# A change to a kernel

A Trainium2 kernel in Tile. Each change is traced through the code before it is run; then its result is given, and at the end why.

## The inputs

From the reference program:

~~~python
D_MODEL = 1024
BATCH = 1
SEQ = 1024
DEPTH = 1
D_CONV = D_MODEL
CONV_A_WIDTH = 3
GDN_HEADS = D_MODEL // 128
HEAD_K = 128
HEAD_V = 128
KEY_DIM = GDN_HEADS * HEAD_K
VAL_DIM = GDN_HEADS * HEAD_V
CONV_QKV_WIDTH = 5
N_DIR = 2
CHUNK = 64
NORM_EPS = 1e-6
L2_EPS = 1e-6
SPLITS = (D_CONV, D_CONV, D_CONV, D_CONV,
          KEY_DIM, KEY_DIM, VAL_DIM, VAL_DIM,
          N_DIR * GDN_HEADS, N_DIR * GDN_HEADS,
          D_MODEL, D_MODEL)
N_IN = sum(SPLITS)
kernel_name = "hybrid_conv_gdn_bidir_adaln"
_drawn_inputs = setup_inputs
def setup_inputs(seed: int = 0) -> dict:
    key = jax.random.key(seed)
    ks = jax.random.split(key, 16)
    f32 = jnp.float32
    x = jax.random.normal(ks[0], (BATCH, SEQ, D_MODEL), f32)
    c = jax.random.normal(ks[1], (BATCH, D_MODEL), f32)
    w_ada = jax.random.normal(ks[2], (DEPTH, D_MODEL, 3 * D_MODEL), f32) * D_MODEL ** -0.5
    b_ada = jax.random.normal(ks[3], (DEPTH, 3 * D_MODEL), f32) * 0.02
    norm_w = 1.0 + 0.01 * jax.random.normal(ks[4], (DEPTH, D_MODEL), f32)
    w_in = jax.random.normal(ks[5], (DEPTH, D_MODEL, N_IN), f32) * D_MODEL ** -0.5
    conv_a_w = jax.random.normal(ks[6], (DEPTH, CONV_A_WIDTH, D_CONV), f32) * CONV_A_WIDTH ** -0.5
    conv_qkv_w = jax.random.normal(ks[7], (DEPTH, CONV_QKV_WIDTH, 2 * KEY_DIM + VAL_DIM), f32) * CONV_QKV_WIDTH ** -0.5
    a_log = jnp.log(jax.random.uniform(ks[8], (DEPTH, N_DIR, GDN_HEADS), f32, 1.0, 16.0))
    dt = jnp.exp(jax.random.uniform(ks[9], (DEPTH, N_DIR, GDN_HEADS), f32,
                                    float(np.log(1e-3)), float(np.log(1e-1))))
    dt_bias = dt + jnp.log(-jnp.expm1(-dt))
    gdn_norm_w = 1.0 + 0.01 * jax.random.normal(ks[10], (DEPTH, HEAD_V), f32)
    w_pa = jax.random.normal(ks[11], (DEPTH, D_CONV, D_MODEL), f32) * D_CONV ** -0.5
    w_pb = jax.random.normal(ks[12], (DEPTH, VAL_DIM, D_MODEL), f32) * VAL_DIM ** -0.5
    w_o = jax.random.normal(ks[13], (DEPTH, D_MODEL, D_MODEL), f32) * D_MODEL ** -0.5
    final_norm_w = 1.0 + 0.01 * jax.random.normal(ks[14], (D_MODEL,), f32)
    return {"x": x, "c": c, "w_ada": w_ada, "b_ada": b_ada, "norm_w": norm_w, "w_in": w_in,
            "conv_a_w": conv_a_w, "conv_qkv_w": conv_qkv_w, "a_log": a_log, "dt_bias": dt_bias,
            "gdn_norm_w": gdn_norm_w, "w_pa": w_pa, "w_pb": w_pb, "w_o": w_o,
            "final_norm_w": final_norm_w}
def setup_inputs(seed=0):
    import zlib
    import numpy as np
    out = dict(_drawn_inputs(seed))
    spreads = {}
    factors = {'norm_w': 5.217, 'gdn_norm_w': 64.0, 'final_norm_w': 33.173, 'a_log': 8.0, 'dt_bias': 8.0}
    for name, (base, spread) in spreads.items():
        noise = np.random.default_rng([zlib.crc32(name.encode()), seed]).standard_normal(out[name].shape)
        drawn = base * np.exp(spread * noise) if base else spread * noise
        out[name] = __import__('jax').numpy.asarray(drawn.astype(out[name].dtype))
    for name, factor in factors.items():
        out[name] = (out[name] * factor).astype(out[name].dtype)
    return out
~~~

## The kernel

This version passes the check below. Parts that the changes do not touch are left out, as marked.

~~~python
from contextlib import ExitStack, contextmanager
import concourse.bass as bass
import concourse.tile as tile
from concourse import mybir
from concourse._compat import with_exitstack
from concourse.masks import make_identity
F32 = mybir.dt.float32
F32R = mybir.dt.float32r
AF = mybir.ActivationFunctionType
ALU = mybir.AluOpType
PSUM = bass.MemoryType.PSUM
DRAM = bass.MemoryType.DRAM
P = 128
T = 1024
KT = 8
# ... lines 16 to 26 stand in the diff
SPLIT = 2
XS = 'apvapvav'
EV = 'vvva'
LW = "gg"
ADA = (0, 1)
LO_POOL = (2, 5)
KORDER = (0, 2, 4, 6, 1, 3, 5, 7)
class Op:
    def __init__(self, engine, issue, cost, extra, table, prio, seq):
        self.engine, self.issue, self.cost, self.extra, self.table = engine, issue, cost, extra, table
        self.key, self.ready, self.left, self.after = (prio, seq), 0.0, 0, []
class Slot:
    def __init__(self):
        self.read, self.write, self.fill = {}, {}, {}
        self.reads, self.writes, self.fills = [], [], []
class Scheduler:
    WINDOW = 3.413
    def __init__(self, pe):
        self.pe, self.t, self.prio, self.seq = pe, 0.0, 2, 0
        self.where, self.count, self.slots = {}, {}, {}
        self.free, self.queue, self.table, self.waiting = {}, {}, None, 0
        self.done, self.held, self.busy = set(), set(), {}
    @contextmanager
    def priority(self, n):
        before, self.prio = self.prio, n
# ... lines 52 to 57 left out
    def clock(self, columns):
        tick = int(self.t / self.WINDOW)
        self.busy[tick] = self.busy.get(tick, 0) + columns
        return 2400.0 if self.busy.get(tick - 1, 0) > 3060 else 1200.0
    def next_slot(self, pool, tag, bufs):
        return id(pool), tag, self.count.get((id(pool), tag), 0) % bufs
    def place(self, ap, pool, tag, bufs):
        self.where[ap.tensor.name] = self.next_slot(pool, tag, bufs)
        self.count[id(pool), tag] = self.count.get((id(pool), tag), 0) + 1
        return ap
    def parts(self, ap):
        name = ap.tensor.name
        slot = self.where.get(name, name)
# ... lines 71 to 103 left out
    def issue(self, op, at):
# ... lines 105 to 109 left out
        for s in op.reads:
            s.reads.remove(op)
            s.read[op.engine] = max(s.read.get(op.engine, 0.0), end)
        for s in op.writes:
            if op.fill:
                s.fills.remove(op)
                s.fill[op.engine] = max(s.fill.get(op.engine, 0.0), end)
            else:
                s.writes.remove(op)
                s.write[op.engine] = max(s.write.get(op.engine, 0.0), end)
# ... lines 120 to 138 left out
    def ready(self, what, *a):
        if what == "need":
# ... lines 141 to 152 left out
    def step(self, stream):
# ... lines 154 to 163 left out
        elif what == "mark":
# ... lines 165 to 181 left out
    def run(self, streams):
        live = [[g, next(g)] for g in streams]
        while live or self.waiting:
            again = True
            while again:
                again = False
                for s in list(live):
                    while s[1][0] in ("need", "tile", "free", "mark") and self.ready(*s[1]) is not None:
                        again = True
                        if not self.step(s):
                            live.remove(s)
                            break
            best = pick = engine = None
            for e, ops in self.queue.items():
                if ops:
                    at = max(self.free.get(e, 0.0), min(op.ready for op in ops))
                    if best is None or at < best:
                        best, engine = at, e
            first = None
            for s in live:
                r = self.ready(*s[1])
                if r is not None and (first is None or r < first):
                    first, pick = r, s
                    if r <= self.t:
                        break
            if pick is not None and (engine is None or max(self.t, first) < best):
                self.t = max(self.t, first)
                if not self.step(pick):
                    live.remove(pick)
            else:
                assert engine is not None, "streams wait for each other"
                op = min((op for op in self.queue[engine] if op.ready <= best), key=lambda op: op.key)
                self.queue[engine].remove(op)
                self.issue(op, best)
class Engine:
    def __init__(self, sched, name, engine):
        self._sched, self._name, self._engine = sched, name, engine
# ... lines 219 to 228 left out
    def __getattr__(self, op):
        real = getattr(self._engine, op)
        def call(*args, **kw):
# ... lines 232 to 235 left out
            table = next((x for x in args if x in (AF.Silu, AF.Exp, AF.Sigmoid)), None) if self._name == "act" else None
# ... lines 237 to 240 left out
def block(ctx: ExitStack, tc: tile.TileContext, x, cT, wada, wadag, badaT, nwT, win, wab, cva, cvq,
          alog, dtb, gnw, wpa, wpb, wo, fnw, out, dbg=None):
    nc = tc.nc
    sched = Scheduler(nc.tensor)
    V, S, G, Q = (Engine(sched, n, e) for n, e in (("dve", nc.vector), ("act", nc.scalar), ("pool", nc.gpsimd),
                                                   ("dma", nc.sync)))
    def pool(name, bufs, **kw):
        return ctx.enter_context(tc.tile_pool(name=name, bufs=bufs, **kw))
# ... lines 249 to 251 left out
    pg = pool("pg", 2, space=PSUM)
    pc = pool("pc", 2, space=PSUM)
    po = pool("po", 2, space=PSUM)
# ... lines 255 to 257 left out
    G.memset(neg_half, -0.5)
    pos_half = cp.tile([P, 16], F32, name="pos_half")
    G.memset(pos_half, 0.5)
# ... lines 261 to 267 left out
    G.memset(one, 1.0)
# ... lines 269 to 275 left out
    def ch(c, w=P):
        return slice(w * c, w * c + w)
# ... lines 278 to 281 left out
    def get(pl, name, *deps):
        return "bank", pl, name, deps
    def free(ps):
        return "free", ps
    def tile_of(pl, shape, tag, name, bufs, dtype=F32):
        return "tile", pl, shape, tag, name, bufs, dtype
    def urgent():
        return sched.priority(0)
# ... lines 290 to 296 left out
    def product_of(name, half, pl=pp):
        ps = yield get(pl, f"pp_{name}_{half}", weights[name][0])
# ... lines 299 to 301 left out
    def load_weights(pl, src, name, tag="w", spare=None):
        hi = yield tile_of(pl, [P, KT * P], f"{tag}hi", f"wh_{name}", 2, F32R)
        lo = yield tile_of(pl, [P, KT * P], f"{tag}lo", f"wl_{name}", 2, F32R)
        for q in range(2):
            if spare is None:
                raw = yield tile_of(wp, [P, 512], "wraw", f"wr_{name}_{q}", 2)
# ... lines 308 to 311 left out
            with sched.priority(1):
                Q.dma_start(raw, src[:, ch(q, 512)])
                S.activation(hi[:, ch(q, 512)], raw, AF.Copy)
                (G if LW[q] == "g" else V).tensor_tensor(lo[:, ch(q, 512)], raw, hi[:, ch(q, 512)].bitcast(F32), ALU.subtract)
        weights[name] = hi, lo
        yield "mark", ("w", name)
    def loader(i=0, n=None):
        while n is None or i < n:
            yield "need", ("want", i)
# ... lines 321 to 324 left out
    def want(src, name):
        wanted.append(None if src is None else (src, name))
        return "mark", ("want", len(wanted) - 1)
    ctx.enter_context(tc.manual_schedule(engines={nc.tensor.engine}))
    gc_ = ctx.enter_context(tc.tile_pool(name="gc", bufs=1))
# ... lines 330 to 333 left out
    def staged(tag, name, dtype=F32):
        return tile_of(hp, [P, T], tag, name, 1, dtype)
    others = {e.engine for e in (nc.vector, nc.scalar, nc.gpsimd, nc.sync)}
    wctx = ctx.enter_context(ExitStack())
    wp = wctx.enter_context(tc.tile_pool(name="wp", bufs=2))
    gctx = ctx.enter_context(ExitStack())
    gctx.enter_context(tc.manual_schedule(engines=others))
    maskF = gc_.tile([P, P], F32, name="maskF")
    maskB = gc_.tile([P, P], F32, name="maskB")
    G.memset(maskF, 0.0)
    G.memset(maskB, 0.0)
    G.affine_select(out=maskF, in_=maskF, pattern=[[1, P]], compare_op=ALU.is_ge, fill=NEG,
                    base=0, channel_multiplier=-1)
    G.affine_select(out=maskB, in_=maskB, pattern=[[-1, P]], compare_op=ALU.is_ge, fill=NEG,
                    base=0, channel_multiplier=1)
    masks = (maskF, maskB)
    xpads = [gc_.tile([P, T + 4], F32, name=f"xpad{i}") for i in range(2)]
    for xp in xpads:
        G.memset(xp[:, 0:2], 0.0)
        G.memset(xp[:, T + 2 : T + 4], 0.0)
    gcm = gc_.tile([P, 16, NC], F32, name="gcm")
# ... lines 355 to 360 stand in the diff
        nw_t = st.tile([P, KT], F32, name="nw_t")
        alog_t = st.tile([P, 16], F32, name="alog_t")
        dtb_t = st.tile([P, 16], F32, name="dtb_t")
        with urgent():
            Q.dma_start(cT_t, cT)
            S.activation(sc_t, cT_t, AF.Silu)
        ones = st.tile([P, P], F32, name="ones")
        G.memset(ones, 1.0)
        triF = st.tile([P, P], F32, name="triF")
        triB = st.tile([P, P], F32, name="triB")
        G.affine_select(out=triF, in_=ones, pattern=[[1, P]], compare_op=ALU.is_ge, fill=0.0,
                        base=0, channel_multiplier=-1)
        G.affine_select(out=triB, in_=ones, pattern=[[-1, P]], compare_op=ALU.is_ge, fill=0.0,
                        base=0, channel_multiplier=1)
        lowh = st.tile([P, P], F32, name="lowh")
        G.affine_select(out=lowh, in_=ones, pattern=[[0, P]], compare_op=ALU.is_ge, fill=0.0,
                        base=63, channel_multiplier=-1)
        triFc = st.tile([P, P], F32, name="triFc")
        triBc = st.tile([P, P], F32, name="triBc")
        sufF = st.tile([P, P], F32, name="sufF")
        sufB = st.tile([P, P], F32, name="sufB")
        V.tensor_tensor(triFc, triF, lowh, ALU.subtract)
        V.tensor_tensor(sufF, ones, triF, ALU.subtract)
        V.tensor_tensor(sufB, ones, triB, ALU.subtract)
        V.tensor_tensor(triBc, lowh, sufB, ALU.subtract)
# ... lines 386 to 393 left out
        Q.dma_start(wabr, wab)
        wab1 = st.tile([P, KT, P], F32R, name="wab1")
        wab2 = st.tile([P, KT, P], F32R, name="wab2")
        G.memset(wab1.bitcast(F32), 0.0)
        G.memset(wab2.bitcast(F32), 0.0)
        S.activation(wab1[:, :, 0:32], wabr, AF.Copy)
        S.activation(wab2[:, :, 0:32], wabr, AF.Copy)
        V.tensor_tensor(wab1[:, :, 32:64], wabr, wab1[:, :, 0:32].bitcast(F32), ALU.subtract)
        xts, sums, junk = [], {}, []
        def load_x(t):
            xt = yield tile_of(st, [P, T], "xt", f"xt{t}", 8)
            xts.append(xt)
            rs = yield tile_of(st, [P, 4], "rs", f"rs{t}", 8)
            Q.dma_start(xt, x[0, ch(t), :])
            yield "mark", ("xl", t)
            S.activation(junk[0], xt, AF.Square, accum_out=rs[:, 0:1])
            V.tensor_scalar(rs[:, 1:2], rs[:, 0:1], 1.0 / T, EPS, ALU.mult, ALU.add)
            G.tensor_tensor(rs[:, 2:3], rs[:, 1:2], neg_half[:, 0:1], ALU.pow)
# ... lines 412 to 415 left out
            else:
                G.tensor_tensor(xt, xt, rs[:, 2:3].to_broadcast([P, T]), ALU.mult)
        def load_ada(k, tiles):
            parts = [t.rearrange("p (d c) -> p d c", d=4) for t in tiles]
            with sched.priority(min(k, 1)):
                for i, t in enumerate(parts):
                    Q.dma_start(t, wada[k, :, 4 * i : 4 * i + 4])
            if k > 2:
                yield "need", ("mod", k - 3)
            acc = yield tile_of(st, [P, 2, 256], "acc", f"acc{k}", 3)
            with sched.priority(ADA[min(k, len(ADA) - 1)]):
                for d in range(4):
                    for i, t in enumerate(parts):
# ... lines 429 to 434 left out
            yield "mark", ("ada", k)
        def loads():
            junk.append((yield staged("hlo7", "junk")))
            for item in ORDER:
# ... lines 439 to 441 left out
                elif item == "b":
                    with urgent():
                        for dst, src in ((badaT_t, badaT), (nw_t, nwT)):
                            Q.dma_start(dst, src)
                        V.tensor_scalar(bp1, badaT_t[:, 8:16], 1.0, None, ALU.add)
                elif item[0] == "a":
                    k = int(item[1])
                    tiles = []
                    for j in range(2):
# ... lines 451 to 453 left out
                        yield "need", ("x", 2 * k - 4 + j) if k < 6 else ("mod", k - 4)
                        tiles.append((yield tile_of(st, [P, T], "xt", f"wada{k}_{j}", 8)))
                    yield from load_ada(k, tiles)
                else:
                    yield "mark", item
            for dst, src in ((cvq_t, cvq), (cva_t, cva), (gnw_t, gnw)):
                Q.dma_start(dst, src)
            Q.dma_start(alog_t, alog.to_broadcast([P, 16]))
            Q.dma_start(dtb_t, dtb.to_broadcast([P, 16]))
        def norm_x():
            nb = 0
            for t in range(8):
                yield "need", ("xl", t)
                xt = xts[t]
                for q in range(2):
                    ps = yield get(pc, f"xtp{t}_{q}", xt)
# ... lines 470 to 479 left out
                yield "mark", ("x", t)
            yield "mark", "x"
        def modulate():
            psm = yield get(pg, "psm")
            for k in range(KT):
                yield "need", ("ada", k)
# ... lines 486 to 494 left out
                yield "mark", ("mod", k)
            yield free(psm)
        def hidden():
            for k in range(KT):
                hx = yield tile_of(st, [P, T], "hx", f"hx{k}", 2)
                if k > 3:
                    yield "need", ("w", "v0")
# ... lines 502 to 504 left out
                for half in range(n):
                    for t in range(8 * half // n, 8 * (half + 1) // n):
                        yield "need", ("x", t)
                    yield "need", ("mod", k)
                    sl = ch(half, T // n)
                    with urgent():
# ... lines 511 to 513 left out
                        (G if k in LO_POOL else V).tensor_tensor(hlo[k][:, sl], hx[:, sl],
                                                                 hhi[k][:, sl].bitcast(F32), ALU.subtract)
                    for i in range(half, half + 3 - n):
                        yield "mark", ("h", k, i)
        abTs = []
        def first_weights():
            for n, name, spare in ((K0, "k0", "hlo5"), (Q0, "q0", "hhi4"), (V0, "v0", "hlo4")):
                yield "need", name
                yield from load_weights(wp if n == V0 else st, win[n], name, "w" if n == V0 else "f", spare)
            yield want(win[K0 + 1], "k1")
        def outer(names):
            banks = {}
            for k in range(KT):
                for half in range(2):
                    yield "need", ("h", k, half)
                    for pl, name in names:
                        if (name, half) not in banks:
                            yield "need", ("w", name)
                            banks[name, half] = yield get(pl, f"{name}_{half}")
                        yield from kmul(banks[name, half], weights[name], k, half)
            return banks
        def first_products():
            banks = yield from outer(((po, "k0"), (pp, "q0")))
            for i, name in enumerate(("k0", "q0")):
# ... lines 538 to 540 left out
        def decay_product():
            yield "need", "x"
            ab = []
            for half in range(2):
                ab.append((yield get(pg, f"ab_{half}")))
                sl = ch(half, 512)
                for k in range(KT):
                    yield "need", ("h", k, half)
                    yield mm(ab[half], wab1[:, k, :], hhi[k][:, sl], start=k == 0, stop=False)
                    yield mm(ab[half], wab2[:, k, :], hlo[k][:, sl], start=False, stop=k == KT - 1)
            abT = yield tile_of(st, [P, T], "xt", "abT", 8)
# ... lines 552 to 556 left out
            yield "mark", "ab"
        def next_products():
            yield "need", "x"
# ... lines 560 to 562 left out
            yield "need", ("w", "k1")
            early["k1"] = []
            for half in range(2):
                early["k1"].append((yield from product_of("k1", half, po)))
        def decays():
            yield "need", "ab"
            S.activation(ea, alog_t, AF.Exp)
            V.tensor_scalar(ea, ea, -1.0, None, ALU.mult)
            abT = abTs[0]
            abp = yield get(pg, "abp", abT)
            for c in range(NC):
                yield mm(abp[:, 32 * c : 32 * c + 32], abT[:, P * c : P * c + P], selab)
            abv = abp[:, 0:256].rearrange("p (c d) -> p d c", c=NC)
            sp = (yield tile_of(st, [P, T], "xt", "sp", 8)).rearrange("p (i a c) -> p i a c", i=8, c=NC)
            xs, ax, e_, z_, z2, pl, g = (sp[:, i] for i in range(7))
            V.tensor_tensor(xs, abv[:, 0:16, :], dtb_t[:, :, None].to_broadcast([P, 16, NC]), ALU.add)
            S.activation(beta, abv[:, 16:32, :], AF.Exp, scale=-1.0)
            V.tensor_scalar(beta, beta, 1.0, None, ALU.add)
            V.reciprocal(beta, beta)
            V.scalar_tensor_tensor(ax, xs, -1.0, xs, ALU.mult, ALU.min)
            S.activation(e_, ax, AF.Exp)
            V.tensor_scalar(z_, e_, 2.0, None, ALU.add)
            V.reciprocal(z_, z_)
            V.tensor_tensor(z_, z_, e_, ALU.mult)
            V.tensor_tensor(z2, z_, z_, ALU.mult)
            V.tensor_scalar(pl, z2, 1.0 / 15, None, ALU.mult)
            for o in (13, 11, 9, 7, 5, 3):
                V.scalar_tensor_tensor(pl, pl, 1.0 / o, z2, ALU.add, ALU.mult)
            V.scalar_tensor_tensor(pl, pl, 1.0, z_, ALU.add, ALU.mult)
            V.tensor_scalar(xs, xs, 0.0, None, ALU.max)
            V.scalar_tensor_tensor(xs, pl, 2.0, xs, ALU.mult, ALU.add)
            yield free(abp)
            V.tensor_tensor(g, xs, ea[:, :, None].to_broadcast([P, 16, NC]), ALU.mult)
            tab = yield get(pg, "tab", g)
            gf, gb = (g[:, 8 * d : 8 * d + 8, :].rearrange("p a c -> p (a c)") for d in range(2))
            for i, (mf, mb) in enumerate(((triFc, triBc), (triF, triB), (sufF, sufB), (ones, ones))):
                yield mm(tab[:, 128 * i : 128 * i + 64], mf, gf)
# ... lines 600 to 605 stand in the diff
            rowsT = yield tile_of(st, [P, T], "xt", "rowsT", 8)
            for i, (src, dst) in enumerate(((gcm, gr_d), (eg, er_d))):
                yield tr(ps[:, ch(i)], src.rearrange("p a c -> p (a c)"))
                S.activation(rowsT[:, ch(i)], ps[:, ch(i)], AF.Copy)
                Q.dma_start(dst.rearrange("a (c p) -> (a c) p", c=NC), rowsT[:, ch(i)])
            yield free(ps)
# ... lines 612 to 619 stand in the diff
        V.tensor_scalar(dst, xp[:, 0:T], cvq_t[:, ct, 0:1], None, ALU.mult)
        for j in range(1, 5):
            V.scalar_tensor_tensor(dst, xp[:, j : j + T], cvq_t[:, ct, j : j + 1], dst, ALU.mult, ALU.add)
        S.activation(dst, dst, AF.Silu)
    npad = [0]
    tiles = {}
    def conv(h, name, ct0, tag, bufs, ready=None):
        xp = xpads[npad[0] % 2]
        npad[0] += 1
        for half in range(2):
            if ready is None or ready:
                ps = ready[half] if ready else (yield from product_of(f"{name}{h}", half))
                with urgent():
                    S.activation(xp[:, 2 + 512 * half : 514 + 512 * half], ps, AF.Copy)
                yield free(ps)
        dst = yield big(tag, f"{name}T{h}", bufs)
        conv5(xp, ct0 + h, dst)
        tiles[name, h] = dst
        yield "mark", (name, h)
    def activated(name, j, dst_d, func):
# ... lines 640 to 646 left out
        Q.dma_start(dst_d[j], xp[:, 2 : T + 2])
    def silu_z(h):
# ... lines 649 to 655 left out
        yield "mark", ("z", h)
    ghead = {}
    def prep_k(h):
        yield ("need", ("k", h))
        if h >= 2:
            yield ("need", ("chain_e", h - 2))
        kT = tiles["k", h]
        ktok = yield big("ktok", f"ktok{h}", 2)
        kss = yield tile_of(gp, [P, 5, NC], "kss", f"kss{h}", 2)
        cols = yield tile_of(gp, [P, 3, 2, NC], "cols", f"cols{h}", 2)
        D = []
        for d in range(2):
            D.append((yield big(f"D{d}", f"D{d}_{h}", 2)))
            Q.dma_start(D[d], gr_d[8 * d + h : 8 * d + h + 1, :].to_broadcast([P, T]))
        N = []
        for d in range(2):
            N.append((yield big(f"N{d}", f"N{d}_{h}", 2)))
        N3 = [n.rearrange("p (c i) -> p c i", c=NC) for n in N]
        for half in range(2):
            ps = yield get(pg, f"ktp{h}_{half}", kT)
            for cc in range(4):
                yield tr(ps[:, ch(cc)], kT[:, ch(4 * half + cc)])
            S.activation(ktok[:, ch(half, 512)], ps, AF.Copy)
            for cc in range(4):
                S.activation(junk, ps[:, ch(cc)], AF.Square, accum_out=kss[:, 0, 4 * half + cc : 4 * half + cc + 1])
            yield free(ps)
        V.tensor_scalar(kss[:, 1], kss[:, 0], EPS, None, ALU.add)
        V.reciprocal(kss[:, 2], kss[:, 1])
        G.tensor_tensor(kss[:, 3], kss[:, 1], pos_half[:, 0:8], ALU.pow)
        bk, nbk, wk = cols[:, 0], cols[:, 1], cols[:, 2]
        for d in range(2):
            V.tensor_tensor(bk[:, d], beta[:, 8 * d + h, :], kss[:, 2], ALU.mult)
        V.tensor_scalar(nbk, bk, -1.0, None, ALU.mult)
# ... lines 689 to 698 stand in the diff
                c = 4 * half + cc
                yield mm(ps[:, ch(cc)], kT[:, ch(c)], kT[:, ch(c)])
            for d in range(2):
                for cc in range(4):
                    c = 4 * half + cc
                    V.scalar_tensor_tensor(N[d][:, ch(c)], ps[:, ch(cc)], nbk[:, d, c : c + 1], D[d][:, ch(c)],
# ... lines 705 to 727 stand in the diff
            yield ("need", ("vb", h - 1))
        Vb = yield tile_of(gp, [P, NC, 32], "Vb", f"Vb{h}", 1)
        Q.dma_start(Vb, s2[1].rearrange("c b r k -> (b r) c k"))
        ghead[h] = dict(kT=kT, ktok=ktok, A=D, D=D, N=N, N3=N3, Vb=Vb, bk=bk, wk=wk, sk=kss[:, 3])
        yield ("mark", ("pk", h))
        yield ("mark", ("inv", h))
    def prep_q(h):
        yield ("need", ("pk", h))
        yield ("need", ("q", h))
        gh = ghead[h]
        kT, D = gh["kT"], gh["D"]
        qT = tiles["q", h]
        qss = yield tile_of(gp, [P, 3, NC], "qss", f"qss{h}", 2)
        qg = [(yield big("qg0", f"qg0_{h}", 2)), qT]
        er = [qg[0], (yield big("er", f"er{h}", 1))]
        for d in range(2):
            Q.dma_start(er[d], er_d[8 * d + h : 8 * d + h + 1, :].to_broadcast([P, T]))
        for half in range(2):
            ps = yield get(pg, f"qk{h}_{half}", kT, qT)
            for cc in range(4):
                c = 4 * half + cc
                yield mm(ps[:, ch(cc)], kT[:, ch(c)], qT[:, ch(c)])
            for d in range(2):
                V.tensor_tensor(D[d][:, ch(half, 512)], ps, D[d][:, ch(half, 512)], ALU.mult)
            yield free(ps)
        for half in range(2):
            ps = yield get(pg, f"qtp{h}_{half}", qT)
            for cc in range(4):
                yield tr(ps[:, ch(cc)], qT[:, ch(4 * half + cc)])
            for cc in range(4):
                S.activation(junk, ps[:, ch(cc)], AF.Square, accum_out=qss[:, 0, 4 * half + cc : 4 * half + cc + 1])
            yield free(ps)
        V.tensor_scalar(qss[:, 1], qss[:, 0], EPS, 128.0, ALU.add, ALU.mult)
        V.reciprocal(qss[:, 1], qss[:, 1])
        for d in range(2):
            V.tensor_tensor(qg[d], qT, er[d], ALU.mult)
        gh.update(qg=qg, qss=qss)
        yield ("need", ("v", h))
        if h >= 2:
            yield ("need", ("out", h - 2))
        vp = gh["vp"] = yield big("vp", f"vp{h}", 2)
        vT, sk = tiles["v", h], gh["sk"]
        for half in range(2):
            ps = yield get(pg, f"vtp{h}_{half}", vT)
            for cc in range(4):
                yield tr(ps[:, ch(cc)], vT[:, ch(4 * half + cc)])
            for cc in range(4):
                c = 4 * half + cc
# ... lines 776 to 787 stand in the diff
        G.memset(T64[0:32, :, 32:64], 0.0)
        G.memset(T64[96:128, :, 0:32], 0.0)
        with urgent():
            (V.transpose(T64[0:32, :, 0:32], N3[0][0:32, :, 0:32]))
            (V.transpose(T64[32:64, :, 32:64], N3[0][32:64, :, 32:64]))
            (V.transpose(T32[64:96], N3[0][64:96, :, 64:96]))
            for b in range(4):
                (V.transpose(N3[1][ch(b, 32), :, ch(b, 32)], Vb[ch(b, 32)]))
            (S.activation(T64[64:96, :, 0:32], Vb[64:96], AF.Copy))
            S.activation(T64[96:128, :, 32:64], Vb[96:128], AF.Copy)
            S.activation(T32[32:64], Vb[32:64], AF.Copy)
        pairs = ((0, 0, 1), (0, 2, 3), (1, 3, 2), (1, 1, 0))
        def t32(d, b):
            if (d, b) in ((0, 2), (1, 1)):
# ... lines 802 to 816 stand in the diff
            for d, b1, b2 in (pairs[0], pairs[2]):
                yield mm(pst[ch(b2, 32), ch(c, 32)], N3[d][ch(b2, 32), c, ch(b2, 32)], y32[ch(b2, 32), c, :])
        with urgent():
            psu3, pst3 = (t[:, 0:256].rearrange("p (c k) -> p c k", c=NC) for t in (psu, pst))
            V.tensor_copy(T64[32:64, :, 0:32], pst3[32:64])
            S.activation(T64[64:96, :, 32:64], pst3[64:96], AF.Copy)
            for i, (d, b1, b2) in enumerate(pairs):
                if i % 2:
                    S.activation(N3[d][ch(b1, 32), :, ch(b2, 32)], psu3[ch(b1, 32)], AF.Copy)
                else:
                    V.tensor_copy(N3[d][ch(b1, 32), :, ch(b2, 32)], psu3[ch(b1, 32)])
        yield free(psu)
# ... lines 829 to 842 stand in the diff
        with urgent():
            for d, b1, b2 in halves2:
                src3 = psu[ch(b1, 64), :].rearrange("p (c k) -> p c k", c=NC)
                if d:
                    S.activation(N3[d][ch(b1, 64), :, ch(b2, 64)], src3, AF.Copy)
# ... lines 848 to 854 stand in the diff
        for i in range(2):
            ob.append((yield get(po, f"o{h}_{i}")))
        cb = []
        for d in range(2):
            cb.append((yield get(pc, f"cb{h}_{d}")))
        St = [None, None]
        seen = [0] * NC
        def omul(c, lt, rt):
            first = sum(seen[4 * (c // 4) : 4 * (c // 4) + 4]) == 0
            seen[c] += 1
            return mm(ob[c // 4][:, ch(c % 4)], lt, rt, start=first,
                      stop=seen[c] == (3 if c in (0, NC - 1) else 4), skip_group_check=True)
        for n in range(NC):
            cs = (n, NC - 1 - n)
            rr = [vp[:, ch(c)] for c in cs]
            if n:
                for d, c in enumerate(cs):
                    yield mm(cb[d][:, 0:128], kT[:, ch(c)], St[d])
                    with urgent():
                        r = yield tile_of(gp, [P, P], f"r{d}", f"r{h}_{d}_{n}", 1)
# ... lines 875 to 877 left out
                for d, c in enumerate(cs):
                    yield omul(c, qg[d][:, ch(c)], St[d])
            vw, vn = [None, None], [None, None]
            for d, c in enumerate(cs):
                yield mm(cb[d][:, 128:256], U[d][:, ch(c)], rr[d])
                if n < NC - 1:
                    with urgent():
                        vw[d] = yield tile_of(gp, [P, P], f"vw{d}", f"vw{h}_{d}_{n}", 1)
                        S.activation(vw[d], cb[d][:, 128:256], AF.Copy, scale=wk[:, d, c : c + 1])
            with urgent():
                for d, c in enumerate(cs):
                    vn[d] = yield tile_of(gp, [P, P], f"vn{d}", f"vn{h}_{d}_{n}", 1)
                    S.activation(vn[d], cb[d][:, 128:256], AF.Copy, scale=bk[:, d, c : c + 1])
            if n < NC - 1:
                for d, c in enumerate(cs):
                    yield mm(cb[d][:, 256:384], ktok[:, ch(c)], vw[d])
                    with urgent():
                        sn = yield tile_of(gp, [P, P], f"S{d}", f"S{h}_{d}_{n}", 2)
# ... lines 896 to 901 left out
            for d, c in enumerate(cs):
                yield omul(c, A[d][:, ch(c)], vn[d])
        for d in range(2):
            yield free(cb[d])
        oss = yield tile_of(gp, [P, 3, NC], "oss", f"oss{h}", 2)
# ... lines 907 to 910 left out
        for c in range(NC):
# ... lines 912 to 916 left out
        G.tensor_tensor(oss[:, 2], oss[:, 1], pos_half[:, 0:8], ALU.pow)
        for c in range(NC):
            V.tensor_scalar(os_[:, ch(c)], os_[:, ch(c)], oss[:, 2, c : c + 1], None, ALU.mult)
        yield ("mark", ("chain_e", h))
        yield ("mark", ("chain", h))
    def head_out(h):
        yield ("need", ("chain", h))
        yield ("need", ("z", h))
        sz, os_ = tiles["z", h], ghead[h]["vp"]
        for half in range(2):
            ps = yield get(po, f"otp{h}_{half}", os_)
            for cc in range(4):
                yield tr(ps[:, ch(cc)], os_[:, ch(4 * half + cc)])
            V.scalar_tensor_tensor(sz[:, ch(half, 512)], ps, gnw_t[:, 0:1], sz[:, ch(half, 512)], ALU.mult, ALU.mult)
            yield free(ps)
        Q.dma_start(yb_d[h], sz)
        yield ("mark", ("out", h))
    def fill():
        jobs = []
        for h in range(H):
            if h > 1:
                jobs.append((K0 + h, f"k{h}", conv(h, "k", 8, "kT", 3), [("chain_e", h - 3)] if h >= 3 else []))
            if h > 1:
                jobs.append((Q0 + h, f"q{h}", conv(h, "q", 0, "qT", 3), [("chain_e", h - 3)] if h >= 3 else []))
# ... lines 941 to 943 left out
        jobs.append((Z0 + H - 1, f"z{H - 1}", silu_z(H - 1), [("out", H - 2)]))
        gates = [(G_A + j, f"ga{j}", activated("ga", j, sga_d, AF.Sigmoid), []) for j in range(8)]
        gates += [(G_B + j, f"gb{j}", activated("gb", j, sgb_d, AF.Sigmoid), []) for j in range(PLAIN[0])]
        mains, total = len(jobs), len(gates)
        def choose():
            share = (total - START - RESERVE) * (mains - len(jobs)) / mains + START
            if gates and jobs and total - len(gates) < int(share):
                return gates.pop(0)
            if jobs and (len(gates) <= RESERVE or all(n in sched.done for n in jobs[0][3])):
                return jobs.pop(0)
            return gates.pop(0) if gates else None
        yield from conv(0, "k", 8, "kT", 3, [])
        yield from conv(0, "q", 0, "qT", 3, [])
        yield from conv(0, "v", 16, "tmp", 2, early["v0"])
        yield from conv(1, "k", 8, "kT", 3, early["k1"])
        job = Q0 + 1, "q1", conv(1, "q", 0, "qT", 3), []
        while job:
            after = choose()
            yield want(*((win[after[0]], after[1]) if after else (None, None)))
            for n in job[3]:
                yield "need", n
# ... lines 965 to 971 stand in the diff
    def bank(pl, name):
        return pl.tile([P, 512], F32, tag="b", name=name)
    def wtile(src, name, order=None):
        hi = wp.tile([P, KT * P], F32R, tag="whi", name=f"wh_{name}")
        lo = wp.tile([P, KT * P], F32R, tag="wlo", name=f"wl_{name}")
        for q in range(2):
            raw = wp.tile([P, 512], F32, tag="wraw", name=f"wr_{name}_{q}")
            Q.dma_start(raw, src[:, ch(q, 512)])
            S.activation(hi[:, ch(q, 512)], raw, AF.Copy)
            G.tensor_tensor(lo[:, ch(q, 512)], raw, hi[:, ch(q, 512)].bitcast(F32), ALU.subtract)
        return hi, lo
    def product(w, mhi, mlo, half, name, order=tuple(range(KT))):
        ps = bank((pp, pg)[half], f"pp_{name}_{half}")
        for i, k in enumerate(order):
            wh, wl = (t[:, ch(i)] for t in w)
            sl = ch(half, 512)
            PE.matmul(ps, wh, mhi[k][:, sl], start=i == 0, stop=False)
            PE.matmul(ps, wh, mlo[k][:, sl], start=False, stop=False)
            PE.matmul(ps, wl, mhi[k][:, sl], start=False, stop=i == KT - 1)
        return ps
# ... lines 992 to 998 left out
    for i, n in enumerate(SUMS):
# ... lines 1000 to 1002 left out
    def sums(m):
        t = []
        for k in (2 * m, 2 * m + 1):
            t.append(yrp.tile([P, T], F32, tag="yr", name=f"hx{k}"))
            (V if k % 2 else G).tensor_tensor(t[-1], hhi[k].bitcast(F32), hlo[k].bitcast(F32), ALU.add)
        b11, b12, b21, b22 = (x[:, ch(half, 512)] for x in t for half in range(2))
        V.tensor_tensor(b11, b12, b11, ALU.subtract)
        V.tensor_tensor(b12, b22, b12, ALU.subtract)
        V.tensor_tensor(b22, b22, b11, ALU.subtract)
        V.tensor_tensor(b21, b21, b22, ALU.subtract)
        for n, x in zip(SUMS, (b11, b22, b12, b21)):
            hi, lo = hop[n][m]
            S.activation(hi, x, AF.Copy)
            (G if n == "T3" else V).tensor_tensor(lo, x, hi.bitcast(F32), ALU.subtract)
    RHS = {"S2": "T2", "A11": "B11", "S1": "T1", "S3": "T3", "A12": "B21", "A22": "T4", "S4": "B22"}
    BANK = {"S2": pg, "A11": pp, "S1": pc, "S3": pg, "A12": pp, "A22": pg, "S4": pc}
    ADDS = {"S1": ((1, 0), (1, 1), ALU.add), "S2": ("S1", (0, 0), ALU.subtract),
            "S3": ((0, 0), (1, 0), ALU.subtract), "S4": ((0, 1), "S2", ALU.subtract)}
    DST = {"ga": G_A, "gb": G_B, "z": Z0, "bg": A_BG, "ax": A_X, "cg": A_CG, "az": A_Z}
    class Pair:
# ... lines 1023 to 1027 left out
        def operand(self, n):
            if n not in self.raw:
# ... lines 1030 to 1035 left out
                else:
                    for b, a in ((1, 0), (1, 1), (0, 0), (0, 1)):
                        t = bw.tile([P, 512], F32, tag="raw", name=f"wr_{self.name}{b}{a}", bufs=8)
                        Q.dma_start(t, self.srcs[b][:, ch(a, 512)])
                        self.raw[b, a] = t
            return self.raw[n]
        def prep(self, n):
# ... lines 1043 to 1046 left out
            G.tensor_tensor(lo, t, hi.bitcast(F32), ALU.subtract)
            self.ops[n] = hi, lo
        def product(self, n):
            pl = po if self.plain and n == "S4" else BANK[n]
# ... lines 1051 to 1055 left out
            for m in range(4):
                mh, ml = hop[RHS[n]][m]
                for i, (w, r) in enumerate(((hi, mh), (hi, ml), (lo, mh))):
# ... lines 1059 to 1067 left out
        def after(self, n, ps):
# ... lines 1069 to 1071 left out
            if n == ("S2" if self.plain else "A11"):
                self.temp("u2", self.banks[pg], u["e1"])
                if self.plain:
                    V.tensor_tensor(u["u2"], self.banks[po], u["u2"], ALU.add)
# ... lines 1076 to 1084 left out
    def stored(name, j0, dst, func, plain=False):
        outs = {}
        def consume(b, half, ps, add):
# ... lines 1088 to 1095 left out
            if outs[b][1] == 2:
                Q.dma_start(dst[j0 + b], o)
# ... lines 1098 to 1100 left out
    def mixed(name, j0, plain=False):
        seen = [0, 0]
        def consume(b, half, ps, add):
# ... lines 1104 to 1127 left out
            if name == "az" and seen[b] == 2:
                Q.dma_start(y_d[j0 + b], a)
# ... lines 1130 to 1137 left out
    pairs += [stored("gb", j, sgb_d, AF.Sigmoid, j == 6) for j in range(PLAIN[1], 8, 2)]
    steps = [(p, n) for p in pairs for n in p.order]
    plain = range(*PLAIN)
    ws = [wtile(win[G_B + plain[0]], f"gb{plain[0]}")]
    for i, j in enumerate(plain):
# ... lines 1143 to 1153 left out
        Q.dma_start(sgb_d[j], xp[:, 2 : T + 2])
    wctx.close()
    bt = tctx.enter_context(tc.tile_pool(name="bt", bufs=1, reuse_waits="tile"))
    for i, (p, n) in enumerate(steps):
# ... lines 1158 to 1165 left out
    wp = ctx.enter_context(tc.tile_pool(name="wp2", bufs=2, reuse_waits="tile", side="right"))
# ... lines 1167 to 1170 left out
    for k in range(KT):
        raw = yrp.tile([P, T], F32, tag="yr", name=f"yr{k}")
        Q.dma_start(raw, y_d[k])
        S.activation(yhi[k], raw, AF.Copy)
        V.tensor_tensor(ylo[k], raw, yhi[k].bitcast(F32), ALU.subtract)
# ... lines 1176 to 1184 left out
    with tc.tile_pool(name="bs", bufs=2, reuse_waits="tile", side="right") as bs:
        for j in range(8):
# ... lines 1187 to 1189 left out
            Q.dma_start(wt, wadag[j])
            sg = bs.tile([P, T], F32, tag="sg", name=f"sga{j}")
            Q.dma_start(sg, sga_d[j])
# ... lines 1193 to 1195 left out
            Q.dma_start(m_d[j], sg)
# ... lines 1197 to 1204 left out
            Q.dma_start(raw, yb_d[j])
            S.activation(bhi[j], raw, AF.Copy)
            V.tensor_tensor(blo[j], raw, bhi[j].bitcast(F32), ALU.subtract)
# ... lines 1208 to 1214 left out
    def load_wo(n, k):
        with tc.high_priority():
            raw = wp.tile([P, 512], F32, tag="wraw", name=f"wor{n}_{k}")
            Q.dma_start(raw, wo[:, k, ch(n, 512)])
# ... lines 1219 to 1227 left out
        G.tensor_tensor(lo, raw, hi.bitcast(F32), ALU.subtract)
        wos[n].append((hi, lo))
    pair = []
    with tc.tile_pool(name="ms", bufs=1, reuse_waits="tile") as ms:
        for j in range(8):
# ... lines 1233 to 1235 left out
            Q.dma_start(m, m_d[j])
            sg = ms.tile([P, T], F32, tag="sg", name=f"sgb{j}")
            Q.dma_start(sg, sgb_d[j])
            for half in range(2):
# ... lines 1240 to 1242 left out
                G.tensor_tensor(m[:, sl], m[:, sl], sg[:, sl], ALU.add)
                S.activation(mhi[j][:, sl], m[:, sl], AF.Copy)
                V.tensor_tensor(mlo[j][:, sl], m[:, sl], mhi[j][:, sl].bitcast(F32), ALU.subtract)
# ... lines 1246 to 1249 left out
    nc.scalar.dma_start(fnw_t, fnw.to_broadcast([P, T]))
    gate_b = ep.tile([P, T], F32, name="gate_b")
    for half in range(2):
        ps = bank((pc, po)[half], f"gbc{half}")
        for jj in range(4):
            j = 4 * half + jj
            PE.matmul(ps[:, ch(jj)], gcol[:, j : j + 1].to_broadcast([P, P]), ident)
# ... lines 1257 to 1259 left out
    for t in range(8):
        Q.dma_start(y[t], x[0, ch(t), :])
# ... lines 1262 to 1275 left out
    for n in range(2):
        for t in range(8):
            if n == 0:
                load_wo(1, t)
            pl = (pp, pg)[t % 2]
# ... lines 1281 to 1284 left out
            if n == 1:
                V.tensor_tensor(ss[3], ss[0], ss[1], ALU.add)
                V.tensor_scalar(ss[3], ss[3], 1.0 / T, EPS, ALU.mult, ALU.add)
                G.tensor_tensor(ss[4], ss[3], neg_half[:, 0:1], ALU.pow)
                V.scalar_tensor_tensor(y[t], y[t], ss[4], fnw_t, ALU.mult, ALU.mult)
                Q.dma_start(out[0, ch(t), :], y[t])
    ss, yl = [sso[:, 7, i : i + 1] for i in range(5)], y[7]
    yf = ep.tile([P, T], F32, name="yf")
    G.tensor_tensor(yf[:, 0:512], yl[:, 0:512], fnw_t[:, 0:512], ALU.mult)
    with tc.high_priority():
        out_product(1, 7, 0, 256, pg)
    V.tensor_tensor(ss[3], ss[0], ss[1], ALU.add)
    V.tensor_scalar(ss[3], ss[3], 1.0 / T, EPS, ALU.mult, ALU.add)
    G.tensor_tensor(yf[:, 512:768], yl[:, 512:768], fnw_t[:, 512:768], ALU.mult)
# ... lines 1299 to 1301 left out
    G.tensor_tensor(ss[4], ss[3], neg_half[:, 0:1], ALU.pow)
    S.activation(yf[:, 512:1024], yf[:, 512:1024], AF.Copy, scale=ss[4])
    V.tensor_scalar(yf[:, 0:512], yf[:, 0:512], ss[4], None, ALU.mult)
    for q, half in ((Q, 0), (nc.scalar, 1)):
# ... lines 1306 to 1351 left out
~~~

## The check

Each version is built for the chip and then run in the instruction-level simulator with its race detector on. The run must end, and the outputs must be finite and agree with the reference within bounds. A version can fail by a data race, a semaphore race, a deadlock, NaN or inf, wrong values, a read of memory that it has not written, or a refusal by the build. The simulator fills memory that was never written with NaN and refuses most reads of bytes that still belong to an earlier tile. Tile gives a tile its slot at its first write; tiles of one tag take their slots in the order in which the code first writes them, while other ready work may be reordered; a deadlock over slots is found when the kernel is built.

## Change 1, to the kernel above

~~~diff
--- before.py
+++ after.py
@@ -16,11 +16,11 @@
 H = 8
 NC = 8
 EPS = 1e-6
-NEG = -1.0e4
+NEG = -1.0e30
 A_BG, A_CG, A_X, A_Z, Q0, K0, V0, Z0, G_A, G_B = (8 * i for i in range(10))
 START = 6
 RESERVE = 3
-PLAIN = (4, 6)
+PLAIN = (2, 6)
 AHEAD = 5
 HOPS = {'same': 0.15, 'other': 0.2, 'from pe': 0.4, 'to pe': 0.35}
 ORDER = "x0 b x1 x2 x3 k0 a0 x4 x5 x6 x7 q0 a1 v0 a2 a3 a4 a5 a6 a7".split()
@@ -355,6 +355,7 @@
     beta = gc_.tile([P, 16, NC], F32, name="beta")
     exps = gc_.tile([P, 3, 16, NC], F32, name="exps")
     negeg = gc_.tile([P, 16, NC], F32, name="negeg")
+    neggc = gc_.tile([P, 16, NC], F32, name="neggc")
     eg, esuf, gl = exps[:, 0], exps[:, 1], exps[:, 2]
     with tc.tile_pool(name="st", bufs=1) as st:
         cT_t = st.tile([P, KT], F32, name="cT_t")
@@ -600,6 +601,7 @@
                 yield mm(tab[:, 128 * i + 64 : 128 * i + 128], mb, gb)
             V.tensor_copy(gcm.rearrange("p a c -> p (a c)"), tab[:, 0:128])
             S.activation(exps.rearrange("p k a c -> p (k a c)"), tab[:, 128:512], AF.Exp)
+            V.tensor_scalar(neggc, gcm, -1.0, None, ALU.mult)
             V.tensor_scalar(negeg, eg, -1.0, None, ALU.mult)
             yield free(tab)
             ps = yield get(pg, "rows_ps", gcm, exps)
@@ -612,8 +614,7 @@
         sched.run([loads(), modulate(), hidden(), norm_x(), first_products(), decay_product(), decays(), next_products(), first_weights(), loader(0, 2)])
     gp = gctx.enter_context(tc.tile_pool(name="gp", bufs=1, reuse_waits="tile"))
     junk = gp.tile([P, P], F32, name="sqj")
-    E2 = gp.tile([P, 32, 32], F32, name="E2")
-    et2 = gp.tile([P, 256], F32, name="et2")
+    et = gp.tile([P, 128], F32, name="et")
     def big(tag, name, bufs=1):
         return tile_of(gp, [P, T], tag, name, bufs)
     def conv5(xp, ct, dst):
@@ -689,10 +690,10 @@
         for d in range(2):
             V.tensor_tensor(wk[:, d], bk[:, d], esuf[:, 8 * d + h, :], ALU.mult)
         for d in range(2):
+            D3 = D[d].rearrange("p (c i) -> p c i", c=NC)
+            V.tensor_tensor(D3, D3, masks[d][:, None, :].to_broadcast([P, NC, P]), ALU.add)
             for c in range(NC):
-                V.scalar_tensor_tensor(D[d][:, ch(c)], D[d][:, ch(c)], gcm[:, 8 * d + h, c : c + 1], masks[d],
-                                       ALU.subtract, ALU.min)
-            S.activation(D[d], D[d], AF.Exp)
+                S.activation(D[d][:, ch(c)], D[d][:, ch(c)], AF.Exp, bias=neggc[:, 8 * d + h, c : c + 1])
         for half in range(2):
             ps = yield get(pg, f"gram{h}_{half}", kT)
             for cc in range(4):
@@ -705,23 +706,28 @@
                                            ALU.mult, ALU.mult)
             yield free(ps)
         Vc = yield tile_of(gp, [P, NC, 32], "Vc", f"Vc{h}", 1)
-        E = E2[ch(h % 2, 64)]
+        E = yield tile_of(gp, [P, 48, 32], "E", f"E{h}", 1)
         s1 = yield tile_of(dr, [2, NC, 4, 32, 32], "s1", f"s1_{h}", 2)
         s2 = yield tile_of(dr, [2, NC, 4, 32, 32], "s2", f"s2_{h}", 2)
         for b in range(4):
             Q.dma_start(s1[0, :, b].rearrange("c r k -> r c k"), N3[0][ch(b, 32), :, ch(b, 32)])
             V.transpose(Vc[ch(b, 32)], N3[1][ch(b, 32), :, ch(b, 32)])
         Q.dma_start(s1[1].rearrange("c b r k -> (b r) c k"), Vc)
-        Q.dma_start(E, s1.rearrange("d c b r k -> (d c b) r k"))
-        G.memset(E.rearrange("p a b -> p (a b)")[:, ::33], 1.0)
-        et = et2[ch(h % 2, 64)]
+        lanes = [E[ch(o, 64)] for o in range(2)]
+        flat = [t.rearrange("p a b -> p (a b)")[:, o : 512 : 34] for o, t in enumerate(lanes)]
+        for o, t in enumerate(lanes):
+            Q.dma_start(t[:, 0:16], s1.rearrange("d c b (r o) k -> o (d c b) r k", o=2)[o])
+            Q.dma_start(t[:, 16:48], s1.rearrange("d c b r k -> (d c b) r k"))
+        G.memset(flat[1], 0.0)
         for p in range(1, 31):
-            n = 31 - p
-            tt = et[:, : p * n].rearrange("q (a b) -> q a b", a=p)
-            G.tensor_tensor(tt, E[:, 0:p, p : p + 1].to_broadcast([64, p, n]),
-                            E[:, p : p + 1, p + 1 :].to_broadcast([64, p, n]), ALU.mult)
-            G.tensor_tensor(E[:, 0:p, p + 1 :], E[:, 0:p, p + 1 :], tt, ALU.add)
-        Q.dma_start(s2.rearrange("d c b r k -> (d c b) r k"), E)
+            m, n = (p + 1) // 2, 31 - p
+            tt = et[:, : m * n].rearrange("q (a b) -> q a b", a=m)
+            G.tensor_tensor(tt, E[:, 0:m, p : p + 1].to_broadcast([P, m, n]),
+                            E[:, 16 + p : 17 + p, p + 1 :].to_broadcast([P, m, n]), ALU.mult)
+            G.tensor_tensor(E[:, 0:m, p + 1 :], E[:, 0:m, p + 1 :], tt, ALU.add)
+        for o, t in enumerate(lanes):
+            G.memset(flat[o], 1.0)
+            Q.dma_start(s2.rearrange("d c b (r o) k -> o (d c b) r k", o=2)[o], t[:, 0:16])
         for b in range(4):
             Q.dma_start(N3[0][ch(b, 32), :, ch(b, 32)], s2[0, :, b].rearrange("c r k -> r c k"))
         if h:
@@ -776,12 +782,12 @@
                 S.activation(vp[:, ch(c)], ps[:, ch(cc)], AF.Copy, scale=sk[:, c : c + 1])
             yield free(ps)
         yield ("mark", ("pq", h))
-    def chain(h):
+    def merge(h):
         yield ("need", ("inv", h))
         if h:
-            yield ("need", ("chain_e", h - 1))
+            yield ("need", ("merged", h - 1))
         gh = ghead[h]
-        kT, ktok, A, N, N3, Vb, bk, wk = (gh[n] for n in ("kT", "ktok", "A", "N", "N3", "Vb", "bk", "wk"))
+        N, N3, Vb = (gh[n] for n in ("N", "N3", "Vb"))
         T64 = yield tile_of(gp, [P, NC, 64], "T64", f"T64_{h}", 1)
         y64 = yield tile_of(gp, [P, NC, 64], "y64", f"y64_{h}", 1)
         T32 = y64[:, :, 0:32]
@@ -802,15 +808,15 @@
                 return T32[ch(b, 32)]
             return T64[ch(b, 32), :, ch(b % 2, 32)]
         y32 = Vb
-        psy = yield get(po, f"psy{h}", T64, T32, *N)
+        psy = yield get(pg, f"psy{h}", T64, T32, *N)
         for c in range(NC):
             for d, b1, b2 in pairs:
                 yield mm(psy[ch(b2, 32), ch(c, 32)], N3[d][ch(b1, 32), c, ch(b2, 32)], t32(d, b1)[:, c, :])
         with urgent():
             V.tensor_copy(y32.rearrange("p c k -> p (c k)"), psy[:, 0:256])
         yield free(psy)
-        psu = yield get(po, f"psu{h}", y32)
-        pst = yield get(po, f"pst{h}", y32)
+        psu = yield get(pg, f"psu{h}", y32)
+        pst = yield get(pg, f"pst{h}", y32)
         for c in range(NC):
             for d, b1, b2 in pairs:
                 yield mm(psu[ch(b1, 32), ch(c, 32)], y32[ch(b2, 32), c, :], N3[d][ch(b2, 32), c, ch(b2, 32)])
@@ -829,14 +835,14 @@
         yield free(pst)
         yield ("mark", ("vb", h))
         halves2 = ((0, 0, 1), (1, 1, 0))
-        psy = yield get(po, f"psz{h}", T64, *N)
+        psy = yield get(pg, f"psz{h}", T64, *N)
         for c in range(NC):
             for d, b1, b2 in halves2:
                 yield mm(psy[ch(b2, 64), ch(c, 64)], N3[d][ch(b1, 64), c, ch(b2, 64)], T64[ch(b1, 64), c, :])
         with urgent():
             V.tensor_copy(y64.rearrange("p c k -> p (c k)"), psy)
         yield free(psy)
-        psu = yield get(po, f"psv{h}", y64)
+        psu = yield get(pg, f"psv{h}", y64)
         for c in range(NC):
             for d, b1, b2 in halves2:
                 yield mm(psu[ch(b1, 64), ch(c, 64)], y64[ch(b2, 64), c, :], N3[d][ch(b2, 64), c, ch(b2, 64)])
@@ -848,7 +854,14 @@
                 else:
                     V.tensor_copy(N3[d][ch(b1, 64), :, ch(b2, 64)], src3)
         yield free(psu)
+        yield ("mark", ("merged", h))
+    def chain(h):
+        yield ("need", ("merged", h))
+        if h:
+            yield ("need", ("chain_e", h - 1))
         yield ("need", ("pq", h))
+        gh = ghead[h]
+        kT, ktok, A, N, bk, wk = (gh[n] for n in ("kT", "ktok", "A", "N", "bk", "wk"))
         qg, qss, vp = gh["qg"], gh["qss"], gh["vp"]
         U = N
         ob = []
@@ -965,7 +978,7 @@
             yield "need", ("w", job[1])
             yield from job[2]
             job = after
-    sched.run([chain(h) for h in range(H)] + [head_out(h) for h in range(H)]
+    sched.run([chain(h) for h in range(H)] + [merge(h) for h in range(H)] + [head_out(h) for h in range(H)]
               + [f(h) for h in range(H) for f in (prep_k, prep_q)] + [fill(), loader(2)])
     gctx.close()
     V, S, G, Q, PE = nc.vector, nc.scalar, nc.gpsimd, nc.sync, nc.tensor
~~~

### Trace

1. Hunks in order.
 - Constants: `NEG` -1e4 to -1e30; `PLAIN` (4, 6) to (2, 6).
 - New `neggc` [128, 16, 8] fp32 in pool `gc`, written in `decays` from `gcm`.
 - `E2` and `et2` go; `et` [128, 128] arrives.
 - `prep_k` decay: one masked add per direction, then eight Exp per direction with a bias column.
 - `prep_k` inversion: tile `E` [128, 48, 32], tag `E`, one slot, two lanes of 64 partitions, new DMA views of `s1` and `s2`.
 - `chain` is split into `merge` and `chain`; banks `psy`, `psu`, `pst`, `psz`, `psv` move from `po` to `pg`; new mark `merged`.
 - `sched.run` gains eight merge streams.

2. `neggc`: who writes it before it is read? `V.tensor_scalar(neggc, gcm, -1.0, None, ALU.mult)` follows the copy into `gcm` on the same engine through the wrapper `V`. All 16 x 8 columns are written in the first `sched.run`, and readers come in the second. The reader takes `neggc[:, 8 * d + h, c : c + 1]`, index at most 15, a [128, 1] bias, which an ACTIVATE accepts per partition. The tile lies in `gc`, which outlives `st`. Closed.

3. Decay values. Old: exp(min(gr - gc, mask)). New: exp((gr + mask) - gc). Masked entries: with `a_log` times 8, the factor exp(a_log) reaches 16^8 = 4.3e9, so cumulative sums can pass 1e9. The old -1e4 would have been too small for an add, but -1e30 swallows them: -1e30 + 1e10 stays about -1e30 and Exp gives 0. No infinity arises, as 1e30 is inside fp32.

4. Unmasked entries lose the clamp at 0. Can gr - gc be positive there? `rowsT` is the transpose of `gcm`, so the diagonal is x - x = 0 exactly. Off the diagonal, each cumulative sum is a product of 0 and ±1 weights with non-positive g. Moving one column along adds a non-positive term or drops a negated one, and rounding is monotone for a fixed order of summation, so the difference stays at or below 0. The one doubt is a summation order that varies by column, where rounding at 1e9 could be tens. The printed code gives both columns to one matmul over the same 128 rows, so no such variation is shown. This is the remaining numerical risk.

5. The masked add's operands: `D3` is [128, 8, 128] and the mask is broadcast [128, 1, 128] to it, both SBUF at partition 0. It writes D in place at identical addresses, which elementwise is harmless. The D tiles were filled by DMA and the wrapper sees the tensor.

6. Inversion algebra. The old loop at pivot p adds E[a, p] * E[p, b] for rows a < p, b > p. Row p is changed only by pivots above p, so at pivot p it is still the original. Copying the original rows to 16..47 and reading `E[:, 16 + p : 17 + p, p + 1 :]` is therefore equivalent.

7. Row ownership: lane o holds row 2a + o at a.
 - p = 1: m = 1, n = 30. Lane 0 updates row 0, as required. Lane 1 updates row 1, which is the pivot row itself and should not change. Its factor is element [1, 1].
 - `flat[1]` starts at 1 with step 34: element 34a + 1 = 32a + (2a + 1), the diagonal of row 2a + 1. It is memset to 0 before the loop, so the addition is 0.
 - p = 15: m = 8, n = 16. Lane 0 takes rows 0..14; lane 1 takes 1..13 plus row 15 with factor 0.
 - p = 16: m = 8; rows 0..14 and 1..15, all below 16.
 - p = 30: m = 15, n = 1; rows 0..28 and 1..29. Row index 16 + 30 = 46 is inside 48.

8. Does `et` hold every product? m * n peaks at p = 15: 8 * 16 = 128; p = 17 gives 9 * 14 = 126, p = 13 gives 7 * 18 = 126. It fits exactly.

9. Diagonals: `flat[0]` covers 0, 34, ..., 510 and `flat[1]` covers 1, 35, ..., 511, sixteen each, all inside the first 512 elements. Both are set to 1 before the store, matching the old unit diagonal. In the loop the lane 0 diagonal is never a factor, because 2a < p there.

10. DMA shapes: the view `"d c b (r o) k -> o (d c b) r k"` indexed by o is [64, 16, 32], matching `t[:, 0:16]`; the second load is [64, 32, 32] into `t[:, 16:48]`. So every byte of E is written before the GpSimd reads. The two stores cover even and odd rows, hence all of `s2`, before the reads of `s2[0, :, b]` and `s2[1]`. Partitions lead the SBUF side. Each GpSimd core's lanes read their own partitions.

11. `E` with one slot: can head h + 1 write it while head h reads? After its tile yields, prep_k(h) emits all E accesses with no yield between, the same form as `Vc`. E's first write and last read are both `Q` DMAs, and Tile orders release and reuse; `et` is one tile shared serially on GpSimd. Nothing printed puts a later head's first write ahead of the earlier release.

12. PSUM moves: `merge` holds `psu` and asks for `pst` from the two-bank `pg`. Can it stick? Other `pg` users in this run are `prep_k` and `prep_q`: each gets one bank, runs matmuls and reads, and frees it with no `need` in between. Two merges cannot hold banks together, as merge(h) needs `("merged", h - 1)`, marked after `yield free(psu)`. `psy` is freed before `psu` is taken, and `pst` is freed before `psz`. The hold always drains. `po` now serves only `ob` and `head_out`, so pressure there falls.

13. Stream cycle? prep_k(h) needs chain_e(h-2) and vb(h-1); vb(h-1) comes from merge(h-1), which needs inv(h-1); chain(h) needs merged(h), chain_e(h-1), pq(h). Every edge goes to a lower head or an earlier phase. Acyclic.

14. Removed wait: the inverse no longer waits for chain_e(h-1), so merge(h) overlaps chain(h-1). Shared buffers? `N0`, `N1` have two slots and prep_k(h) waits for chain_e(h-2). `T64`, `y64` and `Vb` are used only by merge and prep, and merges are serial. chain(h) reads N only after `merged`. The names `kT, ktok, A, N, bk, wk` are rebound in `chain`; unprinted lines there are not judged.

15. `PLAIN`: `fill` now queues gb0 and gb1, the plain section does 2..5, and the stored pairs start at 6 with `j == 6`. All eight are covered. `total` is 10, share starts at 6, and `choose` drains the rest. The body at 1143 to 1153 is left out.

16. Space: gp grows by 6144 + 512 - 5120 = 1536 bytes, gc by 512. The total cannot be formed.

17. Weighing: no certain fault. The riskiest new access is lane 1's odd-pivot update of its own pivot row, closed by `G.memset(flat[1], 0.0)`. Residual risk lies in the dropped clamp and in space. The forecast is a pass.

Verdict before the run: it passes the check (chance of passing: 80 in 100).

### Result

The version passed the check.

## Why change 1 passed

A near version deadlocked:

~~~text
DeadlockException: Deadlock detected!
Tile wr_v2_0_2100 (needed by I-2102, InstDMACopy from kernel.py::238) is waiting for a slot of tag 'wraw' of pool 'wp' (bufs=2); all of that tag's slots are held by wr_q2_0_1997, wr_q2_1_1998.
Tile T64_1_1925 (needed by I-1928, InstMemset from kernel.py::238) is waiting for a slot of tag 'T64' of pool 'gp' (bufs=1); all of that tag's slots are held by T64_0_1017.
If the tiles on a line above must be live at the same time, raise bufs= for their tag or give some of them another tag.
  line 1360, in kernel: build(nc, arrays, schedule_with_timeline_sim=True)
  line 1353, in build: with tile.TileContext(nc, **kw) as tc:
~~~

From that version to this one:

~~~diff
--- before.py
+++ after.py
@@ -785,4 +785,6 @@
     def merge(h):
         yield ("need", ("inv", h))
+        if h:
+            yield ("need", ("merged", h - 1))
         gh = ghead[h]
         N, N3, Vb = (gh[n] for n in ("N", "N3", "Vb"))
~~~

The easiest place to break is the one-slot tag `T64` once the merges run as their own streams. `prep_k(h)` already waits on `("vb", h - 1)` before it marks `("inv", h)`. That is not enough, because merge(0) marks `("vb", 0)` before its `psz` and `psv` products, and the `psz` matmuls still read `T64[ch(b1, 64), c, :]`.

The line that holds it is `yield ("need", ("merged", h - 1))`. The mark `merged` comes after the last `yield free(psu)`, so every access to `T64_0` is emitted before merge(1) asks for `T64`.

The near version lacks only that wait. Its message shows `T64_1_1925`, needed by memset I-1928, waiting for the slot held by `T64_0_1017`, while `wr_v2_0_2100` waits for `wraw` slots held by the two `wr_q2` tiles.

Likely, the memset `G.memset(T64...)` blocked the Pool queue. The `lo` subtractions for `q2`, which run on Pool by `LW = "gg"`, stood behind it, and the products of `q2` waited for them on the tensor queue ahead of the matmuls that would release `T64_0`. The message names the two waits but not those links. The rule comes from the message: a tile waits until its tag has a free slot.

The trace in hindsight. Step 14 decided it with "merges are serial", resting on the wait quoted in step 12. It did not name the stretch from `vb` to `merged`, where the near version broke.

Step 10, "Each GpSimd core's lanes read their own partitions", is false: `G.memset(flat[1], 0.0)` starts at partition 64, so core 0 writes 64 to 79, which core 4 reads in the [128] `tensor_tensor`. Whether a wait separates them on a chip is not run.

Step 12, "`po` now serves only `ob` and `head_out`", is false: `early["k1"]` sits in `po` until conv(1) frees it.

The pass settles step 4's clamp and step 16's space for the simulator and build. Step 14 left the rebound names to unprinted lines.

To carry over. When a stream is split so that successive heads can overlap, check that the wait before a one-slot tile's next request follows the last access of the previous one, not merely a mark set midway such as `vb`.
